# A change to a kernel

A Trainium2 kernel in Tile. Each change is traced through the code before it is run; then its result is given, and at the end why.

## The inputs

From the reference program:

~~~python
D_MODEL = 1024
BATCH = 1
SEQ = 256
DEPTH = 1
GRID_W = 64
CTX_LEN = 256
D_LRU = 512
N_LRU_HEADS = 8
LRU_HEAD_DIM = D_LRU // N_LRU_HEADS
CONV_W = 4
CONV_LEFT = 2
LRU_C = 8.0
D_POOL = 512
POOL_WINDOWS = (2, 4, 8, 16)
N_POOL_GROUPS = len(POOL_WINDOWS)
POOL_GROUP_DIM = D_POOL // N_POOL_GROUPS
D_IN = 2 * D_LRU + D_POOL
D_MIX = D_LRU + D_POOL
N_EXPERTS = 32
TOP_K = 4
D_EXPERT = D_MODEL
SWIGLU_LIMIT = 7.0
SWIGLU_ALPHA = 1.702
LN_EPS = 1e-5
kernel_name = 'hybrid_lru_pool_moe_dit'
_drawn_inputs = setup_inputs
def setup_inputs(seed: int = 0) -> dict:
    key = jax.random.key(seed)
    ks = iter(jax.random.split(key, 40))
    def nrm(shape, s):
        return jax.random.normal(next(ks), shape, jnp.float32) * s
    beta = (8.0 * DEPTH) ** -0.25
    u = jax.random.uniform(next(ks), (DEPTH, 2, D_LRU), jnp.float32, 0.9, 0.999)
    s = u ** (1.0 / LRU_C)
    lru_lambda = jnp.log(s) - jnp.log1p(-s)
    return {
        'x': nrm((BATCH, SEQ, D_MODEL), 1.0),
        'c': nrm((BATCH, D_MODEL), 1.0),
        'ctx': nrm((BATCH, CTX_LEN, D_MODEL), 1.0),
        'c_ctx': nrm((D_MODEL,), 1.0),
        'w_mod': nrm((DEPTH, D_MODEL, 6 * D_MODEL), D_MODEL ** -0.5),
        'b_mod': nrm((DEPTH, 6 * D_MODEL), 0.01),
        'w_in': nrm((DEPTH, D_MODEL, D_IN), D_MODEL ** -0.5),
        'conv_w': nrm((DEPTH, CONV_W, D_LRU), CONV_W ** -0.5),
        'conv_b': nrm((DEPTH, D_LRU), 0.01),
        'gate_a_w': nrm((DEPTH, 2, N_LRU_HEADS, LRU_HEAD_DIM, LRU_HEAD_DIM), LRU_HEAD_DIM ** -0.5),
        'gate_a_b': nrm((DEPTH, 2, D_LRU), 0.01),
        'gate_x_w': nrm((DEPTH, 2, N_LRU_HEADS, LRU_HEAD_DIM, LRU_HEAD_DIM), LRU_HEAD_DIM ** -0.5),
        'gate_x_b': nrm((DEPTH, 2, D_LRU), 0.01),
        'lru_lambda': lru_lambda,
        'pool_w': nrm((DEPTH, N_POOL_GROUPS, POOL_GROUP_DIM, POOL_GROUP_DIM), POOL_GROUP_DIM ** -0.5),
        'pool_b': nrm((DEPTH, D_POOL), 0.01),
        'pool_scale': 1.0 + nrm((DEPTH, D_POOL), 0.02),
        'w_out': nrm((DEPTH, D_MIX, D_MODEL), beta * D_MIX ** -0.5),
        'ln1_g': 1.0 + nrm((DEPTH, D_MODEL), 0.02),
        'ln1_b': nrm((DEPTH, D_MODEL), 0.02),
        'router_w': nrm((DEPTH, D_MODEL, N_EXPERTS), D_MODEL ** -0.5),
        'router_b': nrm((DEPTH, N_EXPERTS), 0.01),
        'exp_w1': nrm((DEPTH, N_EXPERTS, D_MODEL, 2 * D_EXPERT), D_MODEL ** -0.5),
        'exp_b1': nrm((DEPTH, N_EXPERTS, 2 * D_EXPERT), 0.01),
        'exp_w2': nrm((DEPTH, N_EXPERTS, D_EXPERT, D_MODEL), beta * D_EXPERT ** -0.5),
        'exp_b2': nrm((DEPTH, N_EXPERTS, D_MODEL), 0.01),
        'ln2_g': 1.0 + nrm((DEPTH, D_MODEL), 0.02),
        'ln2_b': nrm((DEPTH, D_MODEL), 0.02),
    }
def setup_inputs(seed=0):
    import zlib
    import numpy as np
    out = dict(_drawn_inputs(seed))
    spreads = {}
    factors = {'conv_b': 2.764,
     'gate_a_b': 29.524,
     'gate_x_b': 40.414,
     'pool_b': 8.0,
     'pool_scale': 17.291,
     'router_b': 5.413,
     'exp_b1': 23.458,
     'exp_b2': 8.0,
     'ln2_g': 25.112,
     'ln2_b': 26.838}
    for name, (base, spread) in spreads.items():
        noise = np.random.default_rng([zlib.crc32(name.encode()), seed]).standard_normal(out[name].shape)
        drawn = base * np.exp(spread * noise) if base else spread * noise
        out[name] = jnp.asarray(drawn.astype(out[name].dtype))
    for name, factor in factors.items():
        out[name] = (out[name] * factor).astype(out[name].dtype)
    return out
~~~

## The kernel

This version passes the check below. Parts that the changes do not touch are left out, as marked.

~~~python
import math
from contextlib import ExitStack
import concourse.bass as bass
import concourse.tile as tile
from concourse import mybir
from concourse.bass_utils import run_bass_kernel_spmd
from concourse.masks import make_identity
F32 = mybir.dt.float32
BF16 = mybir.dt.bfloat16
I32 = mybir.dt.int32
AF = mybir.ActivationFunctionType
ALU = mybir.AluOpType
AX = mybir.AxisListType
PSUM = bass.MemoryType.PSUM
ENG = mybir.EngineType
P = 128
D = 1024
KD = D // P
T = 256
NT = 2 * T
GW = 64
ROWS = T // GW
DL = 512
NE = 32
# ... lines 25 to 32 stand in the diff
C_BM = 84
# ... lines 34 to 40 stand in the diff
    es = ExitStack()
    const = es.enter_context(tc.tile_pool(name="const", bufs=1))
    blocks = es.enter_context(tc.tile_pool(name="blocks", bufs=1))
    w_mod, w_in, w_out, w1, w2 = a["w_mod"], a["w_in"], a["w_out"], a["w1"], a["w2"]
    plan = []
    def plan_mod(v):
        for q in range(4):
            src = w_mod[256 * q : 256 * q + 256, D * v : D * v + D]
            plan.append((("mod", v, q), src.rearrange("(k p) n -> p k n", p=P)))
    def plan_in(*blks):
        for blk in blks:
            src = w_in[:, 256 * blk : 256 * blk + 256]
            plan.append((("in", blk), src.rearrange("(k p) n -> p k n", p=P)))
# ... lines 54 to 56 left out
    plan_in(1)
    for hh in range(2):
        plan.append((("gaw", hh), a["gaw"][64 * hh : 64 * hh + 64]))
    plan_mod(2)
    plan_in(4)
    plan.append((("cols",), a["cols"][:, C_RB:]))
    plan_in(5)
    plan_mod(3)
    plan_in(2, 3)
    plan.append((("poolw",), a["poolw"]))
    plan_mod(4)
    for q in (2, 3, 0, 1):
# ... lines 69 to 83 stand in the diff
    def block(tag):
        if tag not in tiles:
            tiles[tag] = blocks.tile([P, 2048], F32, tag=tag, name="blk")
        return tiles[tag]
    def due():
# ... lines 89 to 94 stand in the diff
                tag = slots.pop(0)
                t = block(tag)
                if len(src.shape) == 3:
                    t = t.rearrange("p (k n) -> p k n", k=src.shape[1])
                live[key] = (t, tag)
            if key in (("mod", 1, 3), ("w2", NE - 1, 3)):
                todo += [(t[:, k], src[:, k]) for k in range(2)]
            else:
                todo.append((t, src))
        return todo
    def load(todo):
        for t, src in todo:
            sp.dma_start(t, src)
    def weight(*key):
        return live[key][0]
    def retire(*keys):
        todo = []
        for key in keys:
            slots.append(live.pop(key)[1])
            todo.append(due())
        return todo
    def free(*keys):
        for todo in retire(*keys):
            load(todo)
    def donate(*tags):
        slots.extend(tags)
        load(due())
    cols = const.tile([P, NCOL], F32, name="cols")
    sp.dma_start(cols[:, : C_C + 16], a["cols"][:, : C_C + 16])
    ident = const.tile([P, P], F32, name="ident")
    make_identity(nc, ident)
    eps = const.tile([P, 1], F32, name="eps")
# ... lines 127 to 141 stand in the diff
    ng = const.tile([P, 2], F32, name="ng")
    cmx = const.tile([1, 8], F32, name="cmx")
    lnrow = const.tile([P, 2, T], F32, name="lnrow")
    pool.memset(lnrow, 0.0)
    for c in range(4):
        own[("lnrow", c)] = lnrow[32 * c : 32 * c + 1, :, :]
    def col(c, n=1):
        return cols[:, c : c + n]
    def row_stats(parts, out2, st):
        for h, src in enumerate(parts):
            dve.bn_stats(st[:, h, :], src)
        dve.bn_aggr(out2, st)
        act.activation(out2[:, 1:2], out2[:, 1:2], AF.Sqrt, bias=eps, scale=1.0)
        dve.reciprocal(out2[:, 1:2], out2[:, 1:2])
    def spread(gp, row, sb, ps, tag, dst):
        if gp is not None:
            part = sb.tile([P, T], F32, tag="part", name="part")
            dve.tensor_tensor(part, gp, row, op=ALU.add)
            row = part
        for c2 in range(2):
            bp = ps.tile([P, 2, T], F32, tag=tag, name="bp")
            for c in range(2):
                r = 32 * (2 * c2 + c)
                pe.matmul(bp[:, c, :], ident[:, r : r + 1].to_broadcast([P, P]), row, start=True, stop=True)
            act.activation(dst[:, 512 * c2 : 512 * c2 + 512], bp.rearrange("p c n -> p (c n)"), AF.Copy)
    accp = es.enter_context(tc.tile_pool(name="acc", bufs=1, space=PSUM))
    acc = [[accp.tile([P, 512], F32, tag=f"acc{t}{h}", name="acc") for h in range(2)] for t in range(2)]
    with ExitStack() as px:
        px.enter_context(tc.manual_schedule(engines={ENG.PE, ENG.DVE, ENG.Activation, ENG.Pool}))
        sb = px.enter_context(tc.tile_pool(name="prefix", bufs=1))
        s2 = px.enter_context(tc.tile_pool(name="prefix2", bufs=2))
        ps = px.enter_context(tc.tile_pool(name="ps", bufs=1, space=PSUM))
        mm = px.enter_context(tc.tile_pool(name="mm", bufs=3, space=PSUM))
        csil = sb.tile([P, KD, 32], F32, name="csil")
        ptab = sb.tile([P, 4, T], F32, tag="raw", name="ptab").rearrange("p (h c) n -> p h (c n)", h=2)[0:GW]
        x = block("x").rearrange("p (h d) -> p h d", h=2)
        cx = block("u").rearrange("p (h d) -> p h d", h=2)
        xv = a["x"].rearrange("(h p) d -> p h d", p=P)
        cv = a["ctx"].rearrange("(h p) d -> p h d", p=P)
        act.dma_start(ptab, a["ptab"])
        for h in range(2):
            sp.dma_start(cx[:, h, :], cv[:, h, :])
        for h in range(2):
            sp.dma_start(x[:, h, :], xv[:, h, :])
        bgrow = sb.tile([P, 2, T], F32, name="bgrow")
        pool.memset(bgrow, 0.0)
        act.dma_start(cols[:, C_C + 16 : C_RB], a["cols"][:, C_C + 16 : C_RB])
        own[("cols",)] = cols[:, C_RB:]
        for c in range(4):
            act.dma_start(bgrow[32 * c : 32 * c + 1, :, :], a["bgrow"][c : c + 1])
        gaw = block("gw").rearrange("p (j n) -> p j n", j=16)
        poolw = sb.tile([P, 4, P], F32, name="poolw")
        for hh in range(2):
            r = slice(64 * hh, 64 * hh + 64)
            own[("gaw", hh)] = gaw[r, :, r]
            pool.memset(gaw[r, :, 64 * (1 - hh) : 64 * (1 - hh) + 64], 0.0)
        own[("poolw",)] = poolw
        load(due())
        pool.memset(csil, 0.0)
        sg = sb.tile([P, 2, KD], F32, name="sg")
        c2 = cols[:, C_C : C_C + 16].rearrange("p (i k) -> p i k", i=2)
        act.activation(sg, c2, AF.Tanh, scale=0.5)
# ... lines 204 to 206 left out
        st = sb.tile([P, 2, 6], F32, name="st")
        mv = sb.tile([P, 4, 2], F32, name="mv0")
        nb = sb.tile([P, 4], F32, name="nb")
        def stats0(i):
            src = (x, cx)[i // 2][:, i % 2, :]
# ... lines 212 to 215 left out
        def norm0(i):
            src = (x, cx)[i // 2][:, i % 2, :]
# ... lines 218 to 228 left out
        def turn0(i):
            src = (x, cx)[i]
            for j2 in range(4):
                tr = mm.tile([P, 2, 2, P], F32, tag="mm", name="tr")
# ... lines 233 to 236 left out
                dst = hTs[j2 // 2][:, 2 * (j2 % 2) : 2 * (j2 % 2) + 2, T * i : T * i + T]
# ... lines 238 to 266 left out
        def gemv(v):
            gp = ps.tile([P, T], F32, tag="gv", name="gp")
            for q in range(4):
                w = weight("mod", v, q)
                for kk in range(2):
                    k = 2 * q + kk
                    for c in range(4):
                        pe.matmul(
# ... lines 275 to 279 left out
                            skip_group_check=True,
# ... lines 281 to 287 left out
            cp = mm.tile([P, 2, 4, 2], F32, tag="mm", name="cp")
# ... lines 289 to 305 left out
        dve.tensor_scalar(hgb, col(C_GA, 16), 0.5, None, op0=ALU.mult)
# ... lines 307 to 309 left out
        l1 = sb.tile([P, 8], F32, name="l1")
# ... lines 311 to 314 left out
        dve.tensor_tensor(l1, l0, lam, op=ALU.min)
        act.activation(l1, l1, AF.Exp)
        dve.tensor_scalar(l2, l1, 2.0, None, op0=ALU.add)
        dve.reciprocal(l2, l2)
        dve.tensor_tensor(l1, l1, l2, op=ALU.mult)
        dve.tensor_tensor(l2, l1, l1, op=ALU.mult)
# ... lines 321 to 324 left out
        dve.scalar_tensor_tensor(l1, l1, 2.0, l3, op0=ALU.mult, op1=ALU.mult)
        dve.tensor_scalar(l0, l0, 0.0, None, op0=ALU.max)
        dve.tensor_tensor(l0, l0, l1, op=ALU.add)
        dve.tensor_scalar(hs, l0, -4.0, None, op0=ALU.mult)
        pool.iota(slot, pattern=[[1, P]], base=1, channel_multiplier=0, allow_small_or_imprecise_dtypes=True)
        tri = sb.tile([P, P], BF16, name="tri")
        one1 = sb.tile([P, 1], BF16, name="one1")
        ones = one1.to_broadcast([P, P])
# ... lines 333 to 347 left out
            zp = mm.tile([P, 512], F32, tag="mm", name="zp")
# ... lines 349 to 401 left out
        for g in range(4):
            pads.append(sb.tile([P, ROWS, PADW], F32, tag=f"pad{g}", name="pad"))
            pool.memset(pads[g][:, :, 0:8], 0.0)
            pool.memset(pads[g][:, :, 8 + GW :], 0.0)
        def pool_sums(g):
# ... lines 407 to 410 left out
            for lev in range(g + 1):
                nxt = s2.tile([P, ROWS, PADW], F32, tag="psum", name="nxt")
                if lev == 0:
                    lo, hi, s, r = 1, PADW, 1, 0
                else:
                    s = r = 1 << (lev - 1)
                    lo, hi = lo + s, hi - s
# ... lines 418 to 426 left out
        def pool_map(g):
            pp = mm.tile([P, 512], F32, tag="mm", name="pp")
# ... lines 429 to 475 left out
        xn = block("x").rearrange("p (h d) -> p h d", h=2)
# ... lines 477 to 488 left out
        h2T, xaT = (block("aa")[:, D * i : D * i + D].rearrange("p (k t) -> p k t", k=KD) for i in range(2))
        eq = sb.tile([P, 2, NE], F32, name="eq")
        cum = sb.tile([P, 2, NE], F32, name="cum")
        one = sb.tile([P, NE], F32, name="one")
        selb = sb.tile([P, 2, NE], BF16, name="selb")
        pool.memset(one, 1.0)
        rw = cols[:, C_RW : C_RW + KD * NE].rearrange("p (k n) -> p k n", k=KD)
        def normalise(h):
            parts = []
            for half in range(2):
                s = slice(512 * half, 512 * half + 512)
                sub = s2.tile([P, 512], F32, tag="a2", name="sub")
                dve.tensor_tensor(sub, acc[h][half], g1b[:, s], op=ALU.mult)
                add = dve if half else pool
                add.tensor_tensor(x[:, h, s], sub, x[:, h, s], op=ALU.add)
                parts.append(x[:, h, s])
            mv = s2.tile([P, 2], F32, name="mv")
            row_stats(parts[::-1], mv, st)
            for half in range(2):
                s = slice(512 * half, 512 * half + 512)
                dve.tensor_scalar(xn[:, h, s], x[:, h, s], mv[:, 0:1], mv[:, 1:2], op0=ALU.subtract, op1=ALU.mult)
        def turn1(h):
            trs = []
            for jj in range(2):
                tr = mm.tile([P, 4, P], F32, tag="mm", name="tr")
                for j4 in range(4):
                    j = 4 * jj + j4
                    pe.transpose(tr[:, j4, :], xn[:, h, P * j : P * j + P], ident)
                trs.append(tr)
            return trs
        def route(h, trs):
            for j in range(KD):
                src = trs[j // 4][:, j % 4, :]
                if j >= 4:
                    act.activation(
                        h2T[:, j, :], src, AF.Identity, bias=AB[:, 1, j : j + 1], scale=AB[:, 0, j : j + 1]
                    )
                else:
                    dve.tensor_scalar(
                        h2T[:, j, :], src, AB[:, 0, j : j + 1], AB[:, 1, j : j + 1], op0=ALU.mult, op1=ALU.add
                    )
            for j in range(KD):
                src = trs[j // 4][:, j % 4, :]
                act.activation(
                    xaT[:, j, :], src, AF.Identity, bias=aln[:, 1, j : j + 1], scale=aln[:, 0, j : j + 1]
                )
            if h:
                lp = ps.tile([P, NE], F32, tag="gv", name="lp")
            else:
                lp = mm.tile([P, NE], F32, tag="mm", name="lp")
# ... lines 539 to 541 left out
        def top4a(h, lp):
            lh, gh = lg[:, h, :], ge[:, h, :]
            dve.tensor_tensor(lh, lp, col(C_RB, NE), op=ALU.add)
            dve.max(mx[:, h, :], lh)
            v4 = mx[:, h, 3:4]
            dve.tensor_scalar(gh, lh, v4, None, op0=ALU.is_gt)
        def top4b(h):
            lh, gh, eh, ch, nh = lg[:, h, :], ge[:, h, :], eq[:, h, :], cum[:, h, :], ng[:, h : h + 1]
            v4 = mx[:, h, 3:4]
            dve.tensor_scalar(eh, lh, v4, None, op0=ALU.is_equal)
            dve.tensor_tensor_scan(ch, one, eh, 0.0, op0=ALU.mult, op1=ALU.add)
            dve.tensor_reduce(nh, gh, axis=AX.X, op=ALU.add)
            dve.tensor_scalar(nh, nh, -1.0, 4.0, op0=ALU.mult, op1=ALU.add)
            dve.scalar_tensor_tensor(ch, ch, nh, eh, op0=ALU.is_le, op1=ALU.mult)
# ... lines 556 to 572 stand in the diff
                pe.matmul(
                    acc[h][half][:, P * j4 : P * j4 + P],
                    xaT[:, j, :],
                    ident,
                    start=(j4 == 0),
                    stop=False,
                    skip_group_check=True,
                )
        project(0, (4, 5, 6, 7))
        project(1, (4, 5, 6, 7))
        project(0, (0, 1, 2, 3))
        normalise(0)
# ... lines 585 to 587 left out
        lp = route(0, trs)
        donate("mix")
        normalise(1)
        top4a(0, lp)
        g2p = gemv(5)
        dve.tensor_tensor(bgrow[:, 1, :], g2p, bgrow[:, 1, :], op=ALU.add)
        trs = turn1(1)
        residual(0)
        lp = route(1, trs)
        top4b(0)
        place(0)
# ... lines 599 to 700 stand in the diff
            Y[:, 512 * h + lo : 512 * h + hi],
            start=False,
# ... lines 703 to 813 stand in the diff
        act.activation(mv[:, t, 2:3], mv[:, t, 1:2], AF.Sqrt, bias=eps, scale=1.0)
    def scales(t):
        dve.reciprocal(mv[:, t, 2:3], mv[:, t, 2:3])
        dve.scalar_tensor_tensor(
            mv[:, t, 3:4], mv[:, t, 0:1], -1.0, mv[:, t, 2:3], op0=ALU.mult, op1=ALU.mult
        )
    def finish(t, h, lo=0, hi=512):
        s = slice(512 * h + lo, 512 * h + hi)
        src, dst = acc[t][h][:, lo:hi], y2[:, t, s]
        dve.scalar_tensor_tensor(dst, src, mv[:, t, 0:1], lngb[:, 0, s], op0=ALU.subtract, op1=ALU.mult)
        dve.scalar_tensor_tensor(dst, dst, mv[:, t, 2:3], lngb[:, 1, s], op0=ALU.mult, op1=ALU.add)
    def finish_pool(t, h, lo=0, hi=512):
        s = slice(512 * h + lo, 512 * h + hi)
        src, dst = acc[t][h][:, lo:hi], y2[:, t, s]
        act.activation(dst, src, AF.Identity, bias=mv[:, t, 3:4], scale=mv[:, t, 2:3])
        pool.tensor_tensor(dst, dst, lngb[:, 0, s], op=ALU.mult)
        pool.tensor_tensor(dst, dst, lngb[:, 1, s], op=ALU.add)
    def store(t, h):
        s = slice(512 * h, 512 * h + 512)
        sp.dma_start(ov[:, t, s], y2[:, t, s])
    for t in range(2):
        for h in range(2):
            combine(*back, t, h, 0, 256)
            combine(*back, t, h, 256, 512)
            dve.bn_stats(st[:, t, h, :], acc[t][h])
# ... lines 839 to 849 left out
    finish(1, 1, 0, 256)
    store(1, 1)
    order.close()
    es.close()
def _layout(inp):
    import numpy as np
    f = np.float32
    def c(v):
        return np.asarray(v).reshape(-1, P).T
    g = {k: np.asarray(v) for k, v in inp.items()}
    bm = g["b_mod"][0].reshape(6, D)
# ... lines 861 to 866 stand in the diff
            c(g["c_ctx"]),
            g["conv_w"][0].T.reshape(4, P, 4).transpose(1, 0, 2).reshape(P, 16),
            c(g["conv_b"][0]),
            c(g["gate_a_b"][0]),
            c(g["gate_x_b"][0]),
            c(g["lru_lambda"][0]),
            c(g["pool_b"][0]),
            c(g["pool_scale"][0]),
            c(g["ln1_g"][0]),
            c(g["ln1_b"][0]),
            c(bm[0]),
            c(bm[1]),
            c(bm[3]),
            c(bm[4]),
# ... lines 881 to 886 stand in the diff
    assert cols.shape == (P, NCOL)
    q = D // 4
    om = f(1.0) / (f(10000.0) ** (np.arange(q, dtype=f) / f(q)))
    def emb(n):
        ang = np.arange(n, dtype=f)[:, None] * om[None, :]
        return np.concatenate([np.sin(ang), np.cos(ang)], axis=1).astype(f)
    ptab = np.zeros((GW, 2, 512), f)
    ptab[:ROWS, 0] = emb(ROWS)
    ptab[:, 1] = emb(GW)
    gw = np.stack([g["gate_a_w"][0], g["gate_x_w"][0]])
    gaw = gw.reshape(2, 2, 4, 2, 64, 64).transpose(3, 4, 0, 1, 2, 5).reshape(P, 16, 64)
    return {
        "cols": cols,
        "bgrow": np.stack([bm[2].reshape(4, T), bm[5].reshape(4, T)], axis=1),
        "x": g["x"][0],
        "ctx": g["ctx"][0],
# ... lines 903 to 910 stand in the diff
        "w_out": g["w_out"][0],
        "w1": g["exp_w1"][0],
        "w2": g["exp_w2"][0],
    }
def kernel(**inputs):
    import numpy as np
    import concourse.bacc as bacc
    nc = bacc.Bacc("TRN2", target_bir_lowering=False, num_devices=1)
    arrays, aps = {}, {}
    for name, v in _layout(inputs).items():
        v = np.ascontiguousarray(v)
        arrays[f"in_{name}_dram"] = v
        aps[name] = nc.dram_tensor(f"in_{name}_dram", v.shape, mybir.dt.from_np(v.dtype), kind="ExternalInput").ap()
    out = nc.dram_tensor("out_0_dram", (T, D), F32, kind="ExternalOutput").ap()
# ... lines 925 to 927 left out
    return r.results[0]["out_0_dram"].reshape(1, T, D)
~~~

## The check

Each version is built for the chip and then run in the instruction-level simulator with its race detector on. The run must end, and the outputs must be finite and agree with the reference within bounds. A version can fail by a data race, a semaphore race, a deadlock, NaN or inf, wrong values, a read of memory that it has not written, or a refusal by the build. The simulator fills memory that was never written with NaN and refuses most reads of bytes that still belong to an earlier tile. Tile gives a tile its slot at its first write; tiles of one tag take their slots in the order in which the code first writes them, while other ready work may be reordered; a deadlock over slots is found when the kernel is built. The race detector takes semaphore waits and drains, with what follows from them, as order. Queue order serves between TensorE's matmuls and transposes, except in the row-tile case below; on another engine it does not order a compute instruction's write after an earlier compute instruction's read, whatever the distance. It also counts as data races, when nothing orders them, two engines on one PSUM bank and 32-partition quadrant, reads included; two matmuls from different row tiles of one tiling mode into one bank and quadrant; and two Pool instructions in which different Q7 cores both read or both write the same 16 partitions, the cores being counted from each operand's start partition. A wait on an engine's compute instruction covers its earlier compute instructions. Most reads of SBUF or PSUM bytes last written under another tensor's name are refused, padding included.

## Change 1, to the kernel above

~~~diff
--- before.py
+++ after.py
@@ -25,8 +25,12 @@
 ALPHA = 2.0 ** 0.25
 EPS = 1e-5
 PADW = GW + 16
-CAP = 128
+GS = 32
 RING = 12
+SEQ = (2, 2, 1, 1, 4, 1, 2, 1, 2, 3, 1, 2, 1, 3, 1, 2, 1, 4, 1, 2, 1, 3, 2, 1, 2, 1, 3, 2, 1, 1, 1, 1)
+RANK = (0, 1) + tuple(
+    2 + sum(SEQ[j] > SEQ[i] or (SEQ[j] == SEQ[i] and j < i) for j in range(2, 32)) for i in range(2, 32)
+)
 C_C, C_CC, C_CW, C_CB = 0, 8, 16, 32
 C_GA, C_GX, C_LAM = 36, 44, 52
 C_PB, C_PS, C_LG, C_LB = 60, 64, 68, 76
@@ -34,7 +38,13 @@
 C_RB = C_BM + 32
 C_CNT = C_RB + 32
 C_RW = C_CNT + 4 * GW
-NCOL = C_RW + KD * NE
+C_KR = C_RW + KD * NE
+C_KC = C_KR + NE
+C_EI = C_KC + 1
+C_RK = C_EI + 1
+C_CAP = C_RK + NE
+C_MASK = C_CAP + NE
+NCOL = C_MASK + 4
 def hybrid(tc, a, out):
     nc = tc.nc
     pe, act, dve, pool, sp = nc.tensor, nc.scalar, nc.vector, nc.gpsimd, nc.sync
@@ -69,15 +79,30 @@
         src = w_out[256 * q : 256 * q + 256, :]
         plan.append((("out", q), src.rearrange("(k p) n -> p k n", p=P)))
     plan_mod(5)
-    plan.append((("b1",), a["b1c"]))
+    plan.append((("b1",), a["b1"]))
+    plan.append((("b2",), a["b2"]))
     for c in range(4):
         plan.append((("lnrow", c), a["lnrow"][c : c + 1]))
-    for e in range(NE):
-        for k in range(KD):
-            plan.append((("w1", e, k), w1[e, P * k : P * k + P, :]))
-        for q in range(4):
-            src = w2[e, 256 * q : 256 * q + 256, :]
-            plan.append((("w2", e, q), src.rearrange("(k p) n -> p k n", p=P)))
+    expert = {0: 0, 1: 1}
+    def source(key):
+        kind, p, j = key
+        if p not in expert:
+            expert[p] = nc.values_load(ord_i[0:1, p : p + 1], engines=[ENG.SP], min_val=0, max_val=NE - 1)
+        return expert_source(kind, expert[p], j)
+    def expert_source(kind, e, j):
+        static = isinstance(e, int)
+        if kind == "w1":
+            if static:
+                return w1[e, P * j : P * j + P, :]
+            return w1[bass.ds(e, 1), P * j : P * j + P, :].rearrange("e p n -> p (e n)")
+        if static:
+            return w2[e, 256 * j : 256 * j + 256, :].rearrange("(k p) n -> p k n", p=P)
+        return w2[bass.ds(e, 1), 256 * j : 256 * j + 256, :].rearrange("e (k p) n -> p (e k) n", p=P)
+    for p in range(NE + 1):
+        if p < NE:
+            plan += [(("w1", p, k), source) for k in range(KD)]
+        if p > 0:
+            plan += [(("w2", p - 1, q), source) for q in range(4)]
     plan = plan[::-1]
     slots = [f"r{i}" for i in range(RING)]
     live, own, tiles = {}, {}, {}
@@ -89,6 +114,8 @@
         todo = []
         while plan and (plan[-1][0] in own or slots):
             key, src = plan.pop()
+            if src is source:
+                src = source(key)
             if key in own:
                 t = own[key]
             else:
@@ -127,15 +154,20 @@
     pool.memset(eps, EPS)
     zero = const.tile([P, 1], F32, name="zero")
     pool.memset(zero, 0.0)
-    b1 = const.tile([P, NE, 2 * KD], F32, name="b1")
-    own[("b1",)] = b1.rearrange("p e n -> p (e n)")
+    b1 = const.tile([P, 512], F32, name="b1")
+    b2 = const.tile([P, T], F32, name="b2")
+    own[("b1",)] = b1
+    own[("b2",)] = b2
+    ord_i = const.tile([1, NE], I32, name="ord_i")
+    exc_i = const.tile([1, NE + 1], I32, name="exc_i")
+    S = const.tile([P, NE], F32, name="S")
+    SM = const.tile([P, 4, NE], F32, name="SM")
     AB = const.tile([P, 2, KD], F32, name="AB")
     aln = const.tile([P, 2, KD], F32, name="aln")
     posm = const.tile([P, 2, NE], F32, name="posm")
     gate = const.tile([P, 2, NE], F32, name="gate")
-    cnt_i = const.tile([1, NE + 1], I32, name="cnt_i")
     slot = const.tile([P, P], F32, name="slot")
-    g2b = const.tile([P, D], F32, name="g2b")
+    g2s = const.tile([P, T], F32, name="g2s")
     lg = const.tile([P, 2, NE], F32, name="lg")
     mx = const.tile([P, 2, 8], F32, name="mx")
     ge = const.tile([P, 2, NE], F32, name="ge")
@@ -556,17 +588,47 @@
             dve.tensor_tensor(gh, gh, ch, op=ALU.add)
             dve.tensor_copy(selb[:, h, :], gh)
         def place(h):
-            pp = mm.tile([P, 2, NE], F32, tag="mm", name="pp")
+            pp = mm.tile([P, 3, NE], F32, tag="mm", name="pp")
             if h:
                 pe.matmul(pp[:, 0, :], ones, selb[:, 0, :], start=True, stop=False)
             pe.matmul(pp[:, 0, :], tri, selb[:, h, :], start=(h == 0), stop=True)
+            if h:
+                for t in range(2):
+                    pe.matmul(pp[:, 1, :], ones, selb[:, t, :], start=(t == 0), stop=(t == 1))
+                for c in range(4):
+                    for t in range(2):
+                        pe.matmul(
+                            pp[32 * c : 32 * c + 32, 2, 0:1],
+                            selb[:, t, :],
+                            one1,
+                            start=(t == 0),
+                            stop=(t == 1),
+                            skip_group_check=True,
+                        )
             dve.scalar_tensor_tensor(posm[:, h, :], pp[:, 0, :], 1.0, ge[:, h, :], op0=ALU.add, op1=ALU.mult)
             if h:
-                pe.matmul(pp[:, 1, :], ones, selb[:, 0, :], start=True, stop=False)
-                pe.matmul(pp[:, 1, :], ones, selb[:, 1, :], start=False, stop=True)
-                dve.tensor_copy(cnt_i[:, 0:NE], pp[0:1, 1, :])
-                dve.max(cmx, pp[0:1, 1, :])
-                dve.tensor_copy(cnt_i[:, NE : NE + 1], cmx[:, 0:1])
+                sort(pp[:, 1, :], pp[:, 2, 0:1])
+        def sort(cnt, cntc):
+            key = sb.tile([P, NE], F32, name="key")
+            keyc = sb.tile([P, 2], F32, name="keyc")
+            dve.scalar_tensor_tensor(key, cnt, 64.0, col(C_KR, NE), op0=ALU.mult, op1=ALU.add)
+            dve.scalar_tensor_tensor(keyc[:, 0:1], cntc, 64.0, col(C_KC), op0=ALU.mult, op1=ALU.add)
+            dve.tensor_copy(keyc[:, 1:2], cntc)
+            dve.tensor_scalar(key, key, keyc[:, 0:1], None, op0=ALU.is_gt)
+            dve.tensor_reduce(keyc[:, 0:1], key, axis=AX.X, op=ALU.add)
+            dve.tensor_scalar(S, col(C_RK, NE), keyc[:, 0:1], None, op0=ALU.is_equal)
+            sp2 = mm.tile([1, 2, NE], F32, tag="mm", name="sp2")
+            pe.matmul(sp2[:, 0, :], col(C_EI)[0:NE], S[0:NE], start=True, stop=True)
+            pe.matmul(sp2[:, 1, :], keyc[0:NE, 1:2], S[0:NE], start=True, stop=True)
+            for c in range(4):
+                dve.tensor_scalar(SM[:, c, :], S, col(C_MASK + c), None, op0=ALU.mult)
+            dve.tensor_copy(ord_i, sp2[:, 0, :])
+            exc = key[0:1]
+            dve.tensor_tensor(exc, sp2[:, 1, :], cols[0:1, C_CAP : C_CAP + NE], op=ALU.subtract)
+            dve.tensor_scalar(exc, exc, 0.0, None, op0=ALU.max)
+            dve.max(cmx, exc)
+            dve.tensor_copy(exc_i[:, 0:NE], exc)
+            dve.tensor_copy(exc_i[:, NE : NE + 1], cmx[:, 0:1])
         def residual(h):
             for j in range(KD):
                 half, j4 = j // 4, j % 4
@@ -599,102 +661,140 @@
         residual(1)
         top4a(1, lp)
         top4b(1)
-        spread(None, bgrow[:, 1, :], s2, mm, "mm", g2b)
+        bp = mm.tile([P, T], F32, tag="mm", name="bp")
+        for c in range(4):
+            pe.matmul(
+                bp[32 * c : 32 * c + 32, :],
+                ident[:, 32 * c : 32 * c + 1].to_broadcast([P, 32]),
+                bgrow[:, 1, :],
+                start=True,
+                stop=True,
+                skip_group_check=True,
+            )
         place(1)
-        pool.tensor_scalar(b1[:, :, KD:], b1[:, :, KD:], 1.0, None, op0=ALU.add)
+        act.activation(g2s, bp, AF.Copy)
         donate("aa")
     order = ExitStack()
     order.enter_context(tc.manual_schedule())
-    wk = es.enter_context(tc.tile_pool(name="work", bufs=1))
-    ps = es.enter_context(tc.tile_pool(name="eps", bufs=4, space=PSUM))
+    wk = es.enter_context(tc.tile_pool(name="work", bufs=2))
+    ps = es.enter_context(tc.tile_pool(name="eps", bufs=1, space=PSUM))
     engines = [ENG.PE, ENG.Activation, ENG.DVE, ENG.Pool, ENG.SP]
-    xe = wk.tile([P, KD, 2, CAP], F32, name="xe")
-    aT = wk.tile([P, KD, CAP], F32, name="aT")
-    Y = wk.tile([P, D], F32, name="Y")
-    Pm = wk.tile([P, 2, 2, CAP], F32, name="Pm")
-    Pg = wk.tile([P, 2, CAP], F32, name="Pg")
-    PgT = [wk.tile([CAP, T], F32, name=f"PgT{i}") for i in range(2)]
-    b2 = Y[0:NE]
-    act.dma_start(b2, a["b2"])
-    def bank():
-        return ps.tile([P, 512], F32, tag="mm", name="mm")
-    def maps(e):
-        for i in range(2):
+    groups = [(p, i) for p in range(NE) for i in range(SEQ[p])]
+    NG = len(groups)
+    Y = wk.tile([P, D], F32, name="Y", bufs=1)
+    placed = wk.tile([P, 4, NE], F32, name="placed", bufs=1)
+    def misc(shape):
+        return ps.tile(shape, F32, tag="misc", name="misc")
+    def softmax(h):
+        lh, nh = lg[:, h, :], ng[:, h : h + 1]
+        dve.tensor_scalar(lh, lh, mx[:, h, 0:1], None, op0=ALU.subtract)
+        act.activation(lh, lh, AF.Exp)
+        dve.tensor_tensor(lh, lh, ge[:, h, :], op=ALU.mult)
+        dve.tensor_reduce(nh, lh, axis=AX.X, op=ALU.add)
+        dve.reciprocal(nh, nh)
+        dve.tensor_scalar(gate[:, h, :], lh, nh, None, op0=ALU.mult)
+    def column(m, h, p):
+        if p < 2:
+            return (posm, gate)[m][:, h, p : p + 1]
+        return placed[:, 2 * m + h, p : p + 1]
+    def runs(page):
+        out = []
+        for q, (p, i) in enumerate(groups[4 * page : 4 * page + 4]):
+            if out and out[-1][2] == p:
+                out[-1][1] += GS
+            else:
+                out.append([GS * q, GS, p, GS * i])
+        return out
+    def maps(page):
+        Pm = wk.tile([P, 2, P], F32, name="Pm")
+        for to, n, p, lo in runs(page):
             for h in range(2):
-                dve.tensor_scalar(Pm[:, h, i, :], slot, posm[:, h, e + i : e + i + 1], None, op0=ALU.is_equal)
-    def gather(xo, Pv, n):
-        per = 512 // n
-        for kb in range(KD // per):
-            gx = bank().rearrange("p (k n) -> p k n", k=per)
-            for kk in range(per):
-                k = per * kb + kk
-                for t in range(2):
-                    pe.matmul(
-                        gx[:, kk, :], xn[:, t, P * k : P * k + P], Pv(t), start=(t == 0), stop=(t == 1)
-                    )
-            for kk in range(per):
-                k = per * kb + kk
-                act.activation(
-                    xo(k), gx[:, kk, :], AF.Identity, bias=AB[:, 1, k : k + 1], scale=AB[:, 0, k : k + 1]
-                )
-    def gather_pair():
-        gather(
-            lambda k: xe[:, k].rearrange("p i s -> p (i s)"), lambda t: Pm[:, t].rearrange("p i s -> p (i s)"), 2 * CAP
-        )
-    def gated(dst, Pv, g):
-        for h in range(2):
-            dve.tensor_scalar(dst[:, h, :], Pv(h), g[:, h : h + 1], None, op0=ALU.mult)
-    def turn_map(dst):
-        gt = bank()[:, 0:T]
+                dve.tensor_scalar(
+                    Pm[:, h, to : to + n], slot[:, lo : lo + n], column(0, h, p), None, op0=ALU.is_equal
+                )
+        return Pm
+    def gated(page, Pm):
+        Pg = wk.tile([P, 2, P], F32, name="Pg", bufs=1)
+        for to, n, p, lo in runs(page):
+            for h in range(2):
+                dve.tensor_scalar(
+                    Pg[:, h, to : to + n], Pm[:, h, to : to + n], column(1, h, p), None, op0=ALU.mult
+                )
+        return Pg
+    def gather(Pm, xe, k4):
+        gx = misc([P, 4, P])
+        for kk in range(4):
+            k = 4 * k4 + kk
+            for t in range(2):
+                pe.matmul(gx[:, kk], xn[:, t, P * k : P * k + P], Pm[:, t], start=(t == 0), stop=(t == 1))
+        for kk in range(4):
+            k = 4 * k4 + kk
+            act.activation(
+                xe[:, k], gx[:, kk], AF.Identity, bias=AB[:, 1, k : k + 1], scale=AB[:, 0, k : k + 1]
+            )
+    def turn_map(dst, Pg):
+        gt = misc([P, T])
         for t in range(2):
             pe.transpose(gt[:, P * t : P * t + P], Pg[:, t], ident)
         act.activation(dst, gt, AF.Copy)
-    def gemm1(p, W, xv, after=None):
-        ph = bank().rearrange("p (m s) -> p m s", m=4)
+    def gemm1(W, x, sel, after=None, hooks={}):
+        ph = ps.tile([P, 2, T], F32, tag="ph", name="ph", bufs=2)
         for k in range(KD):
-            for m in range(4):
-                u0 = P * (2 * p + m % 2 + KD * (m // 2))
+            wv = W[k].rearrange("p (s q n) -> p s q n", s=2, q=4)
+            for c in range(4):
                 pe.matmul(
-                    ph[:, m, :],
-                    W[k][:, u0 : u0 + P],
-                    xv(k),
-                    start=(k == 0 and m == 0),
+                    ph[32 * c : 32 * c + 32],
+                    x[:, k],
+                    wv[:, :, c, :],
+                    start=(k == 0),
+                    stop=False,
+                    skip_group_check=True,
+                )
+            if after:
+                load(after[k])
+            if k in hooks:
+                hooks[k]()
+        for c in range(4):
+            pe.matmul(
+                ph[32 * c : 32 * c + 32],
+                sel[c].to_broadcast([P, GS]),
+                b1,
+                start=False,
+                stop=True,
+                skip_group_check=True,
+            )
+        return ph
+    def swiglu(ph, av):
+        sgm = wk.tile([P, T], F32, name="sgm")
+        l1 = wk.tile([P, T], F32, name="l1", bufs=1)
+        dve.tensor_scalar(av, ph[:, 0, :], 7.0, None, op0=ALU.min)
+        act.activation(sgm, av, AF.Sigmoid, scale=1.702)
+        dve.tensor_scalar(l1, ph[:, 1, :], 1.0, -6.0, op0=ALU.add, op1=ALU.max)
+        dve.scalar_tensor_tensor(av, l1, 8.0, av, op0=ALU.min, op1=ALU.mult)
+        dve.tensor_tensor(av, av, sgm, op=ALU.mult)
+    def turn(av, aT):
+        tp = misc([P, 2, 4, GS])
+        for j in range(2):
+            pe.transpose(tp[:, j], av[:, P * j : P * j + P], ident)
+        act.activation(aT, tp, AF.Copy)
+    def gemm2(aT, W, dst, after=None):
+        py = ps.tile([P, T], F32, tag="py", name="py")
+        for k in range(KD):
+            for c in range(4):
+                pe.matmul(
+                    py[32 * c : 32 * c + 32],
+                    aT[:, k % 2, k // 2, :],
+                    W[k // 2][:, k % 2, T * c : T * c + T],
+                    start=(k == 0),
                     stop=(k == KD - 1),
                     skip_group_check=True,
                 )
-            if after:
-                load(after[k])
-        return ph
-    def swiglu(p, ph, bias):
-        t1 = aT[:, 2 * p : 2 * p + 2]
-        l1 = wk.tile([P, 2, CAP], F32, name="l1", bufs=2)
-        sgm = wk.tile([P, 2, CAP], F32, name="sgm", bufs=2)
-        for j in range(2):
-            c = 2 * p + j
-            dve.tensor_scalar(t1[:, j], ph[:, j], bias[:, c : c + 1], 7.0, op0=ALU.add, op1=ALU.min)
-        act.activation(sgm, t1, AF.Sigmoid, scale=1.702)
-        for j in range(2):
-            c = KD + 2 * p + j
-            dve.tensor_scalar(l1[:, j], ph[:, 2 + j], bias[:, c : c + 1], -6.0, op0=ALU.add, op1=ALU.max)
-        dve.scalar_tensor_tensor(t1, l1, 8.0, t1, op0=ALU.min, op1=ALU.mult)
-        dve.tensor_tensor(t1, t1, sgm, op=ALU.mult)
-    def gemm2(W, after=None):
-        py = [bank() for _ in range(2)]
-        for k in range(KD):
-            for h in range(2):
-                pe.matmul(
-                    py[h],
-                    aT[:, k, :],
-                    W[k // 2][:, k % 2, 512 * h : 512 * h + 512],
-                    start=(k == 0),
-                    stop=(k == KD - 1),
-                )
             if after and k % 2:
                 load(after[k // 2])
-        for h in range(2):
-            s = slice(512 * h, 512 * h + 512)
-            dve.tensor_tensor(Y[:, s], py[h], g2b[:, s], op=ALU.mult)
-    def combine(PgT, t, h, lo=0, hi=512):
+        for c in range(4):
+            r = slice(32 * c, 32 * c + 32)
+            dve.tensor_tensor(dst[:, T * c : T * c + T], py[r], g2s[r], op=ALU.mult)
+    def combine(Y, PgT, t, h, lo=0, hi=512):
         pe.matmul(
             acc[t][h][:, lo:hi],
             PgT[:, P * t : P * t + P],
@@ -703,111 +803,142 @@
             stop=False,
             skip_group_check=True,
         )
-    def combine_all(PgT):
+    def combine_all(Y, PgT):
         for h in range(2):
             for t in range(2):
-                combine(PgT, t, h)
-    def softmax(h):
-        lh, nh = lg[:, h, :], ng[:, h : h + 1]
-        dve.tensor_scalar(lh, lh, mx[:, h, 0:1], None, op0=ALU.subtract)
-        act.activation(lh, lh, AF.Exp)
-        dve.tensor_tensor(lh, lh, ge[:, h, :], op=ALU.mult)
-        dve.tensor_reduce(nh, lh, axis=AX.X, op=ALU.add)
-        dve.reciprocal(nh, nh)
-        dve.tensor_scalar(gate[:, h, :], lh, nh, None, op0=ALU.mult)
-    def bias2():
-        dve.tensor_tensor(b2, b2, g2b[0:NE, :], op=ALU.mult)
-        gt = bank()[0:NE, 0:T]
+                combine(Y, PgT, t, h)
+    def arrange():
+        gt = misc([P, 4, P])
+        for m, src in enumerate((posm, gate)):
+            for h in range(2):
+                for c in range(4):
+                    pe.matmul(
+                        gt[32 * c : 32 * c + 32, 2 * m + h],
+                        src[:, h, :],
+                        ident,
+                        start=True,
+                        stop=True,
+                        skip_group_check=True,
+                    )
+        GT = Y[:, 0:512].rearrange("p (m n) -> p m n", m=4)
+        act.activation(GT, gt, AF.Copy)
+        so = misc([P, 4, NE])
+        for m in range(4):
+            pe.matmul(so[:, m], GT[0:NE, m], S[0:NE], start=True, stop=True)
+        dve.tensor_copy(placed, so)
+        dve.tensor_tensor(b2, b2, g2s, op=ALU.mult)
         for t in range(2):
-            pe.transpose(gt[:, P * t : P * t + P], gate[:, t, :], ident)
-        gT = wk.tile([NE, T], F32, name="gT")
-        act.activation(gT, gt, AF.Copy)
-        for h in range(2):
-            for t in range(2):
+            for c in range(4):
+                r = slice(32 * c, 32 * c + 32)
                 pe.matmul(
-                    acc[t][h],
-                    gT[:, P * t : P * t + P],
-                    b2[:, 512 * h : 512 * h + 512],
+                    acc[t][c // 2][:, T * (c % 2) : T * (c % 2) + T],
+                    GT[r, 2 + t],
+                    b2[r],
                     start=False,
                     stop=False,
                     skip_group_check=True,
                 )
-    def overflow(xo):
-        n_max = nc.values_load(cnt_i[0:1, NE : NE + 1], engines=engines, min_val=0, max_val=T)
-        with tc.If(n_max > CAP):
-            W = [block(tag) for tag in slots[:KD]]
-            W2 = [w.rearrange("p (k n) -> p k n", k=2) for w in W[:4]]
-            num = wk.tile([P, 1], F32, name="num")
-            oh = wk.tile([P, 2, NE], F32, name="oh")
-            pc = wk.tile([P, 2, 2], F32, name="pc")
-            bx = wk.tile([P, 2 * KD], F32, name="bx")
+    def overflow():
+        n_max = nc.values_load(exc_i[0:1, NE : NE + 1], engines=engines, min_val=0, max_val=T)
+        with tc.If(n_max > 0, preferred_fallthrough_block=False):
+            W1 = [block(tag) for tag in slots[:KD]]
+            W2 = [block(tag).rearrange("p (k n) -> p k n", k=2) for tag in slots[KD : KD + 4]]
+            extra, extra2 = (block(tag) for tag in slots[KD + 4 : KD + 6])
+            Yx, xx = extra[:, 0:D], extra[:, D:].rearrange("p (k s) -> p k s", k=KD)
+            av, PgT = extra2[:, 0:T], extra2[:, T : 2 * T]
+            aTx = extra2[:, 2 * T : 3 * T].rearrange("p (j c s) -> p j c s", j=2, c=4)
+            oh = extra2[:, 768:896].rearrange("p (m n) -> p m n", m=4)
+            Pm, Pg = (extra2[:, 1024 + T * i : 1024 + T * i + T].rearrange("p (h n) -> p h n", h=2) for i in range(2))
+            small = extra2[:, 1536:1552]
+            num, cap, pc, sel = small[:, 0:1], small[:, 1:2], small[:, 4:8], small[:, 8:12]
             pool.memset(num, 1.0)
             with tc.For_i(0, NE, 1) as i:
-                n_i = nc.values_load(cnt_i[0:1, bass.ds(i, 1)], engines=engines, min_val=0, max_val=T)
-                with tc.If(n_i > CAP):
+                n_i = nc.values_load(exc_i[0:1, bass.ds(i, 1)], engines=engines, min_val=0, max_val=T)
+                with tc.If(n_i > 0):
+                    e = nc.values_load(ord_i[0:1, bass.ds(i, 1)], engines=[ENG.SP], min_val=0, max_val=NE - 1)
                     for k in range(KD):
-                        sp.dma_start(W[k], w1[bass.ds(i, 1), P * k : P * k + P, :].rearrange("e p n -> p (e n)"))
-                    src = a["b1c"].rearrange("p (e n) -> p e n", e=NE)[:, bass.ds(i, 1)]
-                    sp.dma_start(bx, src.rearrange("p e n -> p (e n)"))
-                    dve.tensor_scalar(bx[:, KD:], bx[:, KD:], 1.0, None, op0=ALU.add)
-                    for m, src in enumerate((posm, gate)):
-                        for h in range(2):
-                            dve.scalar_tensor_tensor(
-                                oh[:, h, :], slot[:, 0:NE], num, src[:, h, :], op0=ALU.is_equal, op1=ALU.mult
-                            )
-                        dve.tensor_reduce(pc[:, m, :], oh, axis=AX.X, op=ALU.add)
-                    dve.tensor_scalar(oh[:, :, 0], pc[:, 0, :], -float(CAP), None, op0=ALU.add)
-                    for h in range(2):
-                        dve.tensor_scalar(Pm[:, h, 0, :], slot, oh[:, h, 0:1], None, op0=ALU.is_equal)
-                    gated(Pg, lambda h: Pm[:, h, 0, :], pc[:, 1, :])
-                    gather(xo, lambda t: Pm[:, t, 0, :], CAP)
-                    for p in range(4):
-                        swiglu(p, gemm1(p, W, xo), bx)
-                    turn_map(PgT[0])
+                        sp.dma_start(W1[k], expert_source("w1", e, k))
                     for q in range(4):
-                        src = w2[bass.ds(i, 1), 256 * q : 256 * q + 256, :]
-                        sp.dma_start(W2[q], src.rearrange("e (k p) n -> p (e k) n", p=P))
-                    gemm2(W2)
-                    combine_all(PgT[0])
+                        sp.dma_start(W2[q], expert_source("w2", e, q))
+                    def pick(dst, src, n):
+                        here = slot[:, 0:NE].unsqueeze(1).to_broadcast([P, n, NE])
+                        dve.scalar_tensor_tensor(oh[:, 0:n], here, num, src, op0=ALU.is_equal, op1=ALU.mult)
+                        dve.tensor_reduce(dst, oh[:, 0:n], axis=AX.X, op=ALU.add)
+                    pick(pc, placed, 4)
+                    pick(sel, SM, 4)
+                    pick(cap, col(C_CAP, NE).unsqueeze(1), 1)
+                    dve.tensor_scalar(pc[:, 0:2], pc[:, 0:2], cap, None, op0=ALU.subtract)
+                    for j in range(2):
+                        with tc.If(n_i > P * j):
+                            for h in range(2):
+                                dve.tensor_scalar(Pm[:, h], slot, pc[:, h : h + 1], None, op0=ALU.is_equal)
+                                dve.tensor_scalar(Pg[:, h], Pm[:, h], pc[:, 2 + h : 3 + h], None, op0=ALU.mult)
+                            for k4 in range(2):
+                                gather(Pm, xx, k4)
+                            turn_map(PgT, Pg)
+                            for g in range(4):
+                                r = slice(GS * g, GS * g + GS)
+                                swiglu(gemm1(W1, xx[:, :, r], [sel[:, c : c + 1] for c in range(4)]), av)
+                                turn(av, aTx)
+                                gemm2(aTx, W2, Yx[r])
+                            combine_all(Yx, PgT)
+                            if j == 0:
+                                dve.tensor_scalar(pc[:, 0:2], pc[:, 0:2], -float(P), None, op0=ALU.add)
                 dve.tensor_scalar(num, num, 1.0, None, op0=ALU.add)
-    maps(0)
-    gather_pair()
+    def page_maps(page):
+        Pm = maps(page)
+        return Pm, wk.tile([P, KD, P], F32, name="xe")
+    def second(p, i, q, aT):
+        W2 = [weight("w2", p, j) for j in range(4)]
+        after = retire(*[("w2", p, j) for j in range(4)]) if i + 1 == SEQ[p] else None
+        gemm2(aT, W2, Y[GS * q : GS * q + GS], after)
     softmax(0)
     softmax(1)
-    sgm0 = wk.tile([P, 1], F32, name="sgm0")
-    act.activation(sgm0, zero, AF.Sigmoid)
-    lngb = None
-    for e in range(NE):
-        i = e % 2
-        W1 = [weight("w1", e, k) for k in range(KD)]
-        for p in range(4):
-            after = retire(*[("w1", e, k) for k in range(KD)]) if p == 3 else None
-            ph = gemm1(p, W1, lambda k: xe[:, k, i, :], after)
-            swiglu(p, ph, b1[:, e])
-            if p == 0:
-                gated(Pg, lambda h: Pm[:, h, i, :], gate[:, :, e])
-            if p == 1 and i and e + 1 < NE:
-                maps(e + 1)
-        turn_map(PgT[i])
-        if e == 0:
-            bias2()
-        elif e + 1 < NE:
-            combine_all(PgT[1 - i])
-        if i and e + 1 < NE:
-            gather_pair()
-        if e + 1 == NE:
+    ahead = page_maps(0)
+    for k4 in range(2):
+        gather(*ahead, k4)
+    Pg = gated(0, ahead[0])
+    act.activation(wk.tile([P, 1], F32, name="sgm0", bufs=1), zero, AF.Sigmoid)
+    arrange()
+    lngb, PgT, done = None, None, None
+    for g, (p, i) in enumerate(groups):
+        page, q = g // 4, g % 4
+        hooks = {}
+        if q == 0:
+            xe, back = ahead[1], PgT
+            PgT = wk.tile([P, T], F32, name="PgT")
+            hooks[5] = lambda PgT=PgT, Pg=Pg: turn_map(PgT, Pg)
+        if q in (1, 2) and 4 * page + 4 < NG:
+            hooks[5] = lambda q=q: gather(*ahead, q - 1)
+        if done:
+            av_, aT_ = done[0], wk.tile([P, 2, 4, GS], F32, name="aT")
+            hooks[2] = lambda av_=av_, aT_=aT_: turn(av_, aT_)
+        W1 = [weight("w1", p, k) for k in range(KD)]
+        if not plan and lngb is None:
             lngb = block(slots.pop(0)).rearrange("p (i n) -> p i n", i=2)
-            for i in range(2):
-                spread(None, lnrow[:, i, :], wk, ps, "mm", lngb[:, i, :])
-        W2 = [weight("w2", e, q) for q in range(4)]
-        gemm2(W2, retire(*[("w2", e, q) for q in range(4)]))
-        if e + 2 == NE:
-            combine_all(PgT[i])
-            overflow(lambda k: xe[:, k, 0, :])
-    back = (PgT[(NE - 1) % 2],)
+            for r in range(2):
+                spread(None, lnrow[:, r, :], wk, ps, "misc", lngb[:, r, :])
+        after = retire(*[("w1", p, k) for k in range(KD)]) if i + 1 == SEQ[p] else None
+        ph = gemm1(W1, xe[:, :, GS * q : GS * q + GS], [SM[:, c, p : p + 1] for c in range(4)], after, hooks)
+        av = wk.tile([P, T], F32, name="av")
+        swiglu(ph, av)
+        if q == 0 and 4 * page + 4 < NG:
+            ahead = page_maps(page + 1)
+        if q == 3 and g + 1 < NG:
+            Pg = gated(page + 1, ahead[0])
+        if q == 1 and back is not None:
+            combine_all(Y, back)
+        if done:
+            second(*done[1:], aT_)
+        done = (av, p, i, q)
+    aT = wk.tile([P, 2, 4, GS], F32, name="aT")
+    turn(done[0], aT)
+    overflow()
+    second(*done[1:], aT)
+    back = (Y, PgT)
     ov = out.rearrange("(h p) d -> p h d", p=P)
-    st = wk.tile([P, 2, 2, 6], F32, name="st2")
-    mv = wk.tile([P, 2, 4], F32, name="mv")
+    st = wk.tile([P, 2, 2, 6], F32, name="st2", bufs=1)
+    mv = wk.tile([P, 2, 4], F32, name="mv", bufs=1)
     y2 = block(slots.pop(0)).rearrange("p (t n) -> p t n", t=2)
     def moments(t):
         dve.bn_aggr(mv[:, t, 0:2], st[:, t])
@@ -861,6 +992,8 @@
     t = np.arange(GW)
     cnt = [np.minimum(t + w // 2, GW) - np.maximum(t - w // 2, 0) for w in (2, 4, 8, 16)]
     inv = np.concatenate([(1.0 / n).astype(f) for n in cnt])
+    krow = np.arange(NE)[::-1].astype(f)
+    krow[0:2] += (40000, 20000)
     cols = np.concatenate(
         [
             c(g["c"][0]),
@@ -881,6 +1014,12 @@
             np.broadcast_to(g["router_b"][0], (P, NE)),
             np.broadcast_to(inv, (P, 4 * GW)),
             g["router_w"][0].reshape(KD, P, NE).transpose(1, 0, 2).reshape(P, KD * NE),
+            np.broadcast_to(krow, (P, NE)),
+            krow[np.arange(P) % NE][:, None],
+            (np.arange(P) % NE).astype(f)[:, None],
+            np.broadcast_to(np.array(RANK, f), (P, NE)),
+            np.broadcast_to(GS * np.array(SEQ, f), (P, NE)),
+            (np.arange(P)[:, None] // NE == np.arange(4)[None]).astype(f),
         ],
         axis=1,
     )
@@ -903,8 +1042,8 @@
         "ptab": ptab,
         "gaw": gaw,
         "poolw": g["pool_w"][0].transpose(1, 0, 2),
-        "b1c": g["exp_b1"][0].reshape(NE * 2 * KD, P).T,
-        "b2": g["exp_b2"][0],
+        "b1": g["exp_b1"][0].reshape(NE, 2, 4, T).transpose(2, 0, 1, 3).reshape(P, 512),
+        "b2": g["exp_b2"][0].reshape(NE, 4, T).transpose(1, 0, 2).reshape(P, T),
         "lnrow": np.stack([g[n][0].reshape(4, T) for n in ("ln2_g", "ln2_b")], axis=1),
         "w_mod": g["w_mod"][0],
         "w_in": g["w_in"][0],
~~~

### Trace

1. Hunks in order.
- Constants: `GS=32`, `SEQ`, `RANK`; `cols` grows by 32+1+1+32+32+4 columns.
- Plan: `b2` added; expert weights reordered to `w1 p`, `w2 p-1`, sourced through `values_load(ord_i)` for p≥2.
- `due`: resolves `source` at pop time.
- Const tiles: `b1` [P,512], `b2` [P,256], `ord_i`, `exc_i`, `S`, `SM`, `g2s`.
- `place`/`sort`: `pp` [P,3,32] and `sp2` in tag `mm`; ranking on DVE.
- `bp` in tag `mm` replaces `spread`; `wk` bufs 2; PSUM pool `eps` gets tags `ph` (2), `misc`, `py`.
- `maps`, `gated`, `gather`, `gemm1`, `swiglu`, `turn`, `gemm2` rewritten for 32-slot groups on column tiles.
- `arrange` replaces `bias2`; `overflow` takes 14 blocks; new main loop.
- Host layout: `krow`, tables, `b1`, `b2` by quadrant.

2. PSUM space after the prefix: `acc` 4 banks, `ph` [P,2,256] fp32 = 2 KiB × 2, `misc` at most 2 KiB (`[P,4,P]`, `[P,2,T]`), `py` 1 bank. The total is 8 of 8 and fits.

3. Ring slots. Is `ord_i` read before `sort` writes it? The plan holds 8+8+4 = 20 static entries (`w1 0`, `w1 1`, `w2 0`) before `w1 2`. The read is early only if more than 20 slots exist before `place(1)`. `overflow` unpacks `slots[12:14]` while `w2 31` (4 slots) and `lngb` (1) are held, so it needs 19 in all. With 20: group p=30 starts holding `w1 30`, `w2 29`, `w1 31`. Its retire admits `w2 30` and `w2 31`, `second` frees 4, `lngb` pops one, and 15 remain at `overflow`. Only `RING=12`, `donate("mix")` and `donate("aa")` are printed; any other donations are left out, so this stays open.

4. `place(1)`. `pp[:,0]` completes with `stop=True` before the `start=True` of `pp[:,1]`. The Trainium skill, page "PSUM — Partial Sum Buffer", states that a first matmul clears bits and not data, so the finished sums survive. Each `pp[32c:32c+32,2,0:1]` pair opens and closes in its own quadrant, with K=128 from partition 0. All 128 partitions of `cntc` are written before `keyc` reads them.

5. `sort`. The key is `cnt*64+krow`, at most 256·64+31 = 16415, below the offsets 20000 and 40000. Experts 0 and 1 therefore get ranks 0 and 1, matching `expert = {0: 0, 1: 1}`. Keys are distinct, so `S` is a permutation repeated per quadrant. Both `sp2` matmuls take operands `[0:NE]`, which is row tile 0, and queue order serves. The new `cols` lie above `C_RB` and arrive with `("cols",)`. Each DVE instruction has at most one PSUM tensor input.

6. `bp` and `g2s`. The stationary `ident[:,32c]` broadcast picks `bgrow` row 32c into quadrant c, K=128. `act.activation(g2s, bp)` fills all of `g2s` before `arrange` and `gemm2` read it.

7. Main loop. `SEQ` sums by eights to 14+15+15+12 = 56 groups, 14 full pages. Page 0 is (0,0),(0,1),(1,0),(1,1), so its `maps` use `posm` directly and not the unwritten `placed`. Page 1 is mapped at g=0, after `arrange`.
- g=0: `turn_map` at k=5.
- g=1: `turn` of group 0, gather half 0, `second` into `Y[0:32]`.
- g=4: `second` of group 3 into `Y[96:128]`.
- g=5: `combine_all(Y, back)` is written before `second` of group 4 overwrites `Y[0:32]`, and Tile orders that write after the read.
- g=55: the tail runs `turn`, `overflow`, `second`.

`Pg` (bufs 1) is read at q=0 and rewritten at q=3. The two-slot tags `av`, `aT`, `xe`, `PgT` never have three live tiles. Each `misc` tile is drained by ACT or DVE before the next is written, so no slot cycle forms.

8. `gemm1` and `gemm2`. `start=(k == 0)` is issued per quadrant c on `ph[32c:32c+32]`, and quadrants of a bank are independent. The hooks write the `misc` bank, not `ph`. The bias matmul selects partition 32c+e through `SM[:,c,p]`, and the host puts column quarter c of expert e at row 32c+e, which agrees. The removed `+1.0` on `b1` reappears in `l1`. `aT[:,k%2,k//2]` holds features 256·(k//2)+128·(k%2), the rows of `W[k//2][:,k%2]`. All these matmuls are K=128 from partition 0.

9. `arrange`, first part. `gt` receives K=128 matmuls, each `start=True, stop=True`, on four column tiles. `GT` in `Y[:,0:512]` is fully written. The `so` matmuls use `GT[0:NE]` and `S[0:NE]`, row tile 0 only. No conflict arises here.

10. `arrange`, last loop. Operands are `GT[r, 2 + t]` and `b2[r]` with `r = slice(32 * c, 32 * c + 32)`: K=32, M=128, N=256. The Trainium skill, page "TensorE: Matmul & The Clock Gate", states that the row tile follows the operands' start partition and that matmuls on distinct row groups run concurrently. For t=0:
- c=0: row tile 0, `acc[0][0][:,0:256]`.
- c=1: row tile 32, `acc[0][0][:,256:512]`.
- c=2: row tile 64, `acc[0][1][:,0:256]`.
- c=3: row tile 96, `acc[0][1][:,256:512]`.

Each `acc[t][h]` is one [P,512] fp32 tile, one bank, and each output spans all four quadrants. Does anything separate c=0 from c=1? They are adjacent on the TensorE queue, in one tiling mode. They write disjoint columns and read tiles that are both ready before c=0, so no data dependence calls for a semaphore. No drain or other engine's instruction stands between them. `skip_group_check=True` is named for the accumulation group and adds no printed wait. The PSUM page states that different row tiles cannot share a bank at once, that software must synchronise them, and that a different address in the same bank and quadrant still collides. The check does not accept queue order across row tiles of one tiling mode in one bank and quadrant. The removed `bias2` used `gT` and `b2` from partition 0 only, so this pairing is new. It occurs four times, unconditionally, before the main loop.

11. `overflow`. The `extra2` views 0:256, 256:512, 512:768, 768:896, 1024:1536 and 1536:1552 are disjoint and each is written before it is read. `pc` drops by `cap`, then by 128, covering up to 256 excess tokens. It runs after step 10 in any case. The definition of `preferred_fallthrough_block` is not printed, and the Trainium skill does not say.

12. Weighing. No printed line forces a refusal at build; the slot count of step 3 rests on omitted lines and counts for neither side. The ranking and layouts trace correctly. The one fault that follows from printed lines is step 10: matmuls from row tiles 0 and 32 into the bank of `acc[0][0]` with queue order alone, present on every schedule. The forecast is a data race reported in `arrange`.

Verdict before the run: it fails with a data race (chance of passing: 10 in 100).

### Result

The version failed with a data race.

~~~text
PsumBankConflict: PSUM bank conflict (core 0): PE WRITE(acc_94) and the earlier PE WRITE(acc_94) both use PSUM bank 0, partitions 0-31, and nothing orders them: the earlier instruction is PE instruction #505 and engine PE is only synchronized with PE instructions through #504. PSUM collision: two Tensor Engine matmuls from different row tiles (stationary operands at SBUF partitions 0 and 32, tiling mode 32x128) write the same PSUM bank quadrant (partitions 0-127 and 0-127) without ordering. The PE array runs different row tiles of one tiling mode concurrently; on trn2 this is NRT error 1004 (PSUM_COLLISION) at 4 or more fp32 columns per matmul and silently wrong sums at 1-2 columns.
Prior Instruction I-1218 :  PE Matmult wait:S[DVE_49]>=215 out=[dt.float32@acc_94_set:[[512, 128], [1, 256]]] in=[dt.float32@b2_73_set:[[256, 32], [1, 256]], dt.float32@Y_1140_set+256:[[1024, 32], [1, 128]]] start_tensor_calc=False stop_tensor_calc=False tile_size=(32, 128) tile_position=(0, 0) 
Current Instruction I-1219 :  PE Matmult out=[dt.float32@acc_94_set+256:[[512, 128], [1, 256]]] in=[dt.float32@b2_73_set+8192:[[256, 32], [1, 256]], dt.float32@Y_1140_set+33024:[[1024, 32], [1, 128]]] start_tensor_calc=False stop_tensor_calc=False tile_size=(32, 128) tile_position=(32, 0) 
~~~

## Trying a fix

Step 10 found this fault: I-1218 and I-1219 (PE #505 unwaited) are its c=0 and c=1 matmuls into `acc_94`, with `b2` starting at partitions 0 and 32. A mask on `b2` lets every product contract all 128 partitions, in one row tile, without changing the layout.

~~~diff
--- before.py
+++ after.py
@@ -828,11 +828,13 @@
         dve.tensor_copy(placed, so)
         dve.tensor_tensor(b2, b2, g2s, op=ALU.mult)
-        for t in range(2):
-            for c in range(4):
-                r = slice(32 * c, 32 * c + 32)
+        for c in range(4):
+            lo = T * (c % 2)
+            bq = Y[:, 512 + lo : 512 + lo + T]
+            dve.tensor_scalar(bq, b2, col(C_MASK + c), None, op0=ALU.mult)
+            for t in range(2):
                 pe.matmul(
-                    acc[t][c // 2][:, T * (c % 2) : T * (c % 2) + T],
-                    GT[r, 2 + t],
-                    b2[r],
+                    acc[t][c // 2][:, lo : lo + T],
+                    GT[:, 2 + t],
+                    bq,
                     start=False,
                     stop=False,
~~~

All eight matmuls now have K=128 from partition 0, so no two row tiles meet in a bank. `GT` repeats the gates in each quadrant and the mask keeps quadrant c of `b2`, so the sum is unchanged. `bq` uses `Y` columns 512 to 1023, free beside `GT`; Tile orders their reuse from c=2 and later writes to `Y`. No space is added. The remaining risk is a later fault in the main loop or `overflow`, which the stopped run may have hidden. Chance of passing: 77 in 100.

The patched version passed the check.

The run confirms that the race is gone and that `arrange`, the main loop and the tail meet the check; the patched version was not run on a chip. The patch cures the fault: the eight matmuls remain, but none contracts 32 rows at partitions 32, 64 or 96. It no longer uses four row tiles, adds four masking instructions on DVE, and makes the masks for c=2 and c=3 wait for the matmuls of c=0 and c=1, whose columns of `Y` they reuse.

## Why change 1 failed

The rule stands in the message and in the Trainium skill, page "PSUM — Partial Sum Buffer", which agree: different row tiles of one tiling mode may not use one bank and quadrant at once, and software must order them. At 256 columns per matmul a chip would raise the collision error (not run). The old `bias2` was safe because `gT` and `b2` both started at partition 0.

The trace in hindsight. Step 10 decided it and named the pair that was reported. Step 3 rested on left-out lines for the donations, and its count of 20 slots was assumed; step 11 left `preferred_fallthrough_block` open. The failing version built, so neither caused a refusal. The patched version differs only in the bias loop of `arrange`, so the slots sufficed, though the exact count of 20 stays unprinted, and the ranking of step 5 and the layouts of step 8 held in the simulator for these inputs.

To carry over. When a change slices matmul operands to fewer than 128 partitions at different start partitions, list the PSUM bank and quadrants that each matmul writes. Two matmuls from different row tiles of one tiling mode into one bank and quadrant need more order than the TensorE queue gives, such as a semaphore wait, even at disjoint columns.
